# A change to a kernel

A Trainium2 kernel in raw Bass. Each change is traced through the code before it is run; then its result is given, and at the end why.

## The inputs

From the reference program:

~~~python
D_MODEL = 2048
BATCH = 1
SEQ = 512
DEPTH = 1
N_MIXERS = 4
N_HEADS = 16
HEAD_DIM = D_MODEL // N_HEADS
MLA_HEADS = 16
MLA_Q_LORA = 512
MLA_KV_LORA = 512
MLA_NOPE = 128
MLA_ROPE = 64
MLA_V = 128
ROPE_THETA = 10000.0
HGRN_EXPAND = 128
HGRN_HEADS = D_MODEL // HGRN_EXPAND
HGRN_KDIM = HGRN_EXPAND
HGRN_VDIM = D_MODEL // HGRN_HEADS
HGRN_CHUNK = 64
Q_BLOCK = 128
MOBA_BLOCK = 256
MOBA_TOPK = 3
MOBA_Q_CHUNK = 16
D_FF = 4 * D_MODEL
ALPHA = float((2 * DEPTH) ** 0.25)
BETA = float((8 * DEPTH) ** -0.25)
LN_EPS = 1e-5
RMS_EPS = 1e-6
N_MLA_LAYERS = len(range(0, DEPTH, N_MIXERS))
N_HGRN_LAYERS = len(range(1, DEPTH, N_MIXERS))
N_SB_LAYERS = len(range(2, DEPTH, N_MIXERS))
N_MOBA_LAYERS = len(range(3, DEPTH, N_MIXERS))
kernel_name = "hybrid_mla_hgrn2_stickbreak_moba_deepnorm"
F32 = jnp.float32
_drawn_inputs = setup_inputs
def setup_inputs(seed: int = 0) -> dict:
    key = jax.random.key(seed)
    ks = jax.random.split(key, 20)
    def dense(k, shape, fan_in, scale=1.0):
        return jax.random.normal(k, shape, F32) * (scale * fan_in ** -0.5)
    def gain(k, shape):
        return 1.0 + 0.05 * jax.random.normal(k, shape, F32)
    D = D_MODEL
    mla_in_w = MLA_Q_LORA + MLA_KV_LORA + MLA_ROPE
    return {
        "x": jax.random.normal(ks[0], (BATCH, SEQ, D), F32),
        "mla_w_in": dense(ks[1], (N_MLA_LAYERS, D, mla_in_w), D),
        "mla_q_norm": gain(ks[2], (N_MLA_LAYERS, MLA_Q_LORA)),
        "mla_kv_norm": gain(ks[3], (N_MLA_LAYERS, MLA_KV_LORA)),
        "mla_w_uq": dense(ks[4], (N_MLA_LAYERS, MLA_Q_LORA, MLA_HEADS * (MLA_NOPE + MLA_ROPE)), MLA_Q_LORA),
        "mla_w_ukv": dense(ks[5], (N_MLA_LAYERS, MLA_KV_LORA, MLA_HEADS * (MLA_NOPE + MLA_V)), MLA_KV_LORA),
        "mla_w_o": dense(ks[6], (N_MLA_LAYERS, MLA_HEADS * MLA_V, D), MLA_HEADS * MLA_V, BETA),
        "hgrn_w_in": dense(ks[7], (N_HGRN_LAYERS, D, 4 * D), D),
        "hgrn_lb_logits": 0.1 * jax.random.normal(ks[8], (DEPTH, D), F32),
        "hgrn_o_norm": gain(ks[9], (N_HGRN_LAYERS, D)),
        "hgrn_w_o": dense(ks[10], (N_HGRN_LAYERS, D, D), D, BETA),
        "sb_w_in": dense(ks[11], (N_SB_LAYERS, D, 3 * D), D),
        "sb_w_o": dense(ks[12], (N_SB_LAYERS, D, D), D, BETA),
        "moba_w_in": dense(ks[13], (N_MOBA_LAYERS, D, 3 * D), D),
        "moba_w_o": dense(ks[14], (N_MOBA_LAYERS, D, D), D, BETA),
        "ln_g": gain(ks[15], (DEPTH, 2, D)),
        "ln_b": 0.02 * jax.random.normal(ks[16], (DEPTH, 2, D), F32),
        "mlp_w1": dense(ks[17], (DEPTH, D, D_FF), D),
        "mlp_w2": dense(ks[18], (DEPTH, D_FF, D), D_FF, BETA),
    }
def setup_inputs(seed=0):
    import zlib
    import numpy as np
    out = dict(_drawn_inputs(seed))
    spreads = {}
    factors = {'mla_q_norm': 8.0, 'mla_kv_norm': 8.0}
    for name, (base, spread) in spreads.items():
        noise = np.random.default_rng([zlib.crc32(name.encode()), seed]).standard_normal(out[name].shape)
        drawn = base * np.exp(spread * noise) if base else spread * noise
        out[name] = __import__('jax').numpy.asarray(drawn.astype(out[name].dtype))
    for name, factor in factors.items():
        out[name] = (out[name] * factor).astype(out[name].dtype)
    return out
~~~

## The kernel

This version passes the check below. Parts that the changes do not touch are left out, as marked.

~~~python
import concourse.bass as bass
from concourse import mybir
from contextlib import ExitStack
P = 128
D = 2048
S = 512
KD = D // P
TT = S // P
LORA = 512
KL = LORA // P
HEADS = 16
PAIRS = HEADS // 2
# ... lines 13 to 19 left out
HB = 1024
# ... lines 21 to 42 left out
A22, A11, A12, S1, S2, S3, S4 = range(7)
STEP_OF = (A11, A12, S2, S1, S3, S4, A22)
STEPS = 7
UP_ACT_AT = (64, 32, 96, 48, 0, 80, 16)
DOWN_ACT_AT = (64, 72, 32, 40, 48, 16, 24)
HT = S // 2
HK = KD // 2
# ... lines 50 to 57 left out
UNITS = 2 * STEPS
# ... lines 59 to 65 left out
KB = 1024
O_CHUNKS = 2
O_PERIODS = 2 * O_CHUNKS
# ... lines 69 to 89 left out
def mla_mlp_program(nc, xT, x, w, w_out, w_up, w_down, const, gain, ln, out):
    f32, f32r = mybir.dt.float32, mybir.dt.float32r
    ALU, ACT, AX = mybir.AluOpType, mybir.ActivationFunctionType, mybir.AxisListType
    with ExitStack() as ctx:
# ... lines 94 to 105 left out
        def sem(name):
            return ctx.enter_context(nc.semaphore(name))
# ... lines 108 to 117 left out
        halves = (slice(0, 64), slice(64, 128))
# ... lines 119 to 129 left out
        o_b11, o_b21, o_b12, o_t3 = (sb(f"o_{name}", [P, 2, HB], at=base + at * KB)
                                     for name, at in (("b11", 24), ("b21", 72), ("b12", 126), ("t3", 156)))
        o_b22 = [sb(f"o_b22_{i}", [P, 2, HB], at=base + at * KB) for i, at in enumerate((134, 164))]
# ... lines 133 to 136 left out
        first_raw = sb("first_raw", [P, SLOTS, HB], at=base + 64 * KB)
        raw = sb("raw", [P, RAWS, HB], at=base + 164 * KB)
        place[0] = base + 172 * KB
        w_hi, w_lo = sb("w_hi", [P, SLOTS, HB], f32r), sb("w_lo", [P, SLOTS, HB], f32r)
# ... lines 141 to 156 left out
        up_act = [None] * STEPS
        for step, left in enumerate(STEP_OF):
            up_act[left] = tuple(sb(f"up_{part}{left}", [P, HK, HT], f32r, at=base + (UP_ACT_AT[step] + 8 * i) * KB)
                                 for i, part in enumerate(("hi", "lo")))
        a21 = up_act[S3]
        norm_t = sb("norm_t", [P, KD, 2, HT], at=base + 112 * KB)
        sum_1 = sb("sum_1", [P, HK, HT], at=base + 80 * KB)
        sum_2 = sb("sum_2", [P, HK, HT], at=base + 88 * KB)
        b11_0, b12, t3, b22_0, b21_0, b22_1 = (sb(f"up_{name}", [P, HB], at=base + (148 + 4 * i) * KB)
                                               for i, name in enumerate(("b11_0", "b12", "t3", "b22_0", "b21_0", "b22_1")))
        b11_1, b21_1 = (sb(f"up_{name}_1", [P, HB], at=base + (134 + 4 * i) * KB) for i, name in enumerate(("b11", "b21")))
# ... lines 168 to 176 left out
        d_b22_0, d_b12, d_b11 = (sb(f"d_{name}", [P, 2, HB], at=base + (144 + 8 * i) * KB)
                                 for i, name in enumerate(("b22_0", "b12", "b11")))
        d_b21 = sb("d_b21", [P, 2, HB], at=base + 134 * KB)
        d_t3, d_b22_1 = sb("d_t3", [P, 2, HB], at=base + 56 * KB), sb("d_b22_1", [P, 2, HB], at=base)
        d_b22 = (d_b22_0, d_b22_1)
        rows_kept = nc.dram_tensor("rows_kept", (TT, P, D), f32).ap()
        o_kept = nc.dram_tensor("o_kept", (STEPS, P, 2, PAIRS, HT), f32).ap()
        acts_kept = nc.dram_tensor("acts_kept", (DOWN_CHUNKS, STEPS, P, 2, CK, HT), f32).ap()
        bank = ctx.enter_context(nc.psum_tensor("bank", [P, 8, 512], f32))
        def transpose_bank(n):
            return bank[:, (6, 7, 2, 3)[n % 4] if n < HK else 4 + n % 4, :]
# ... lines 188 to 216 left out
        o_hi_made, o_lo_made, o_stored = sem("o_hi_made"), sem("o_lo_made"), sem("o_stored")
# ... lines 218 to 220 left out
        o_t_made, o_w_hi, o_w_lo, o_w_lo_b = sem("o_t_made"), sem("o_w_hi"), sem("o_w_lo"), sem("o_w_lo_b")
# ... lines 222 to 224 left out
        row_normed, gained, dve_normed = sem("row_normed"), sem("gained"), sem("dve_normed")
        out_made, out_biased = [sem(f"out_made{t}") for t in range(TT)], sem("out_biased")
        ln_spread = sem("ln_spread")
        rows_spilled = [sem(f"rows_spilled{i}") for i in range(2)]
# ... lines 229 to 235 stand in the diff
        up_unit = sem("up_unit")
        p_kept, c21_made, c_made = sem("p_kept"), sem("c21_made"), sem("c_made")
        h_relu, h_made, h_sums = sem("h_relu"), sem("h_made"), sem("h_sums")
        h_hi_made, h_lo_made, h_stored = sem("h_hi_made"), sem("h_lo_made"), sem("h_stored")
# ... lines 240 to 249 left out
        def _(sp):
# ... lines 251 to 254 left out
            def load_rest(j, g):
                sp.dma_start(first_raw[:, j, FIRST_COLS:HB], w[2 * j, :, FIRST_COLS:HB]).then_inc(first_loaded[g], 16)
# ... lines 257 to 295 left out
            def load_o_act(c, s):
                sp.dma_start(o_act[s][:, :, :, :].bitcast(f32), o_kept[s, :, :, CK * c:CK * c + CK, :]).then_inc(o_act_loaded[s], 16)
# ... lines 298 to 302 left out
            sp.wait_ge(o_stored, 32 * CK)
            load_o(o_b11, 0, 0, o_b11_loaded)
            for s in range(3):
                load_o_act(0, s)
            sp.wait_ge(proj_done, 6 * PAIRS)
# ... lines 308 to 313 left out
            sp.wait_ge(o_stored, 32 * (PAIRS - 1))
            load_o_act(0, 3)
            load_o_act(0, 5)
            sp.wait_ge(pv_done, HEADS)
            load_row(2, 0)
# ... lines 319 to 332 stand in the diff
                def next_o_act(s):
                    if q == 1:
                        sp.wait_ge(o_part, 2 * UNITS * q + 4 * (s + 1))
                        load_o_act(1, s)
                if 1 <= q < O_PERIODS - 1:
                    sp.wait_ge(o_w_lo, STEPS * (q - 1) + 6)
# ... lines 339 to 342 left out
                if 0 < q < O_PERIODS - 1:
                    sp.wait_ge(o_w_lo, STEPS * q + 4)
# ... lines 345 to 347 left out
                if 0 < q < O_PERIODS - 1:
# ... lines 349 to 352 left out
                if q < O_PERIODS - 1:
                    sp.wait_ge(o_w_lo, STEPS * q + 7)
# ... lines 355 to 361 left out
            sp.wait_ge(o_w_lo, STEPS * (O_PERIODS - 1) + 5)
            sp.wait_ge(o_w_lo_b, STEPS * (O_PERIODS - 1) + 5)
            load_up(b21[0], 0, 3, b21_loaded[0])
            load_up(b22[1], 1, 2, b22_loaded[1])
            sp.wait_ge(o_w_lo, STEPS * (O_PERIODS - 1) + 6)
            sp.wait_ge(o_w_lo_b, STEPS * (O_PERIODS - 1) + 6)
# ... lines 368 to 387 left out
            sp.wait_ge(up_lo, 6)
            load_up(b12, 2, 1, b12_loaded)
            sp.wait_ge(up_lo, 7)
            load_up(b21[0], 2, 3, b21_loaded[0])
# ... lines 392 to 398 stand in the diff
            load_up(b12, 3, 1, b12_loaded)
            sp.wait_ge(up_t_made, 4)
            sp.wait_ge(up_lo, up_parts(2, 2))
            load_up(b11[0], 4, 0, b11_loaded[0])
# ... lines 403 to 435 left out
            for q in range(PERIODS):
                c = q // 2
                def next_act(s):
                    if q % 2 and c < DOWN_CHUNKS - 1:
                        sp.wait_ge(down_part, 2 * UNITS * q + 4 * (s + 1))
# ... lines 441 to 477 left out
            def store_piece(t, i):
                cols = slice(PIECE * i, PIECE * i + PIECE)
# ... lines 480 to 490 left out
        def _(pool):
            def rest(turn, s):
                pool.wait_ge(w_hi_made, SLOTS * turn + s + 1)
                pool.tensor_tensor(w_lo[:, s, :], raw[:, s % RAWS, :], w_hi[:, s, :].bitcast(f32), ALU.subtract)\
# ... lines 495 to 501 left out
            def plain_rest(n):
                pool.wait_ge(up_hi, n + 1)
                pool.tensor_tensor(w_lo[:, PLAIN_SLOT[n], :], (b11[0], b12, b21[0], b22[0])[n][:, :],
                                   w_hi[:, PLAIN_SLOT[n], :].bitcast(f32), ALU.subtract).then_inc(up_lo, 1)
            plain_rest(B11)
# ... lines 507 to 512 stand in the diff
            def beside_evictions(q, i):
                if i == 0:
                    pool.wait_ge(down_lo_b, STEPS * q + 3)
                elif i == 1:
                    pool.wait_ge(down_t_made, 8 * q + 8)
                elif i == 2:
# ... lines 519 to 540 left out
            for t in range(TT):
                for i in range(CG if t < TT - 1 else 2):
                    part = slice(PIECE * i, PIECE * i + PIECE)
# ... lines 544 to 546 left out
        def _(act):
# ... lines 548 to 554 left out
            act.dma_start(first_raw[:, 0, FIRST_COLS:HB], w[0, :, FIRST_COLS:HB]).then_inc(first_loaded[3], 16)
# ... lines 556 to 558 left out
            def second_weights(s):
                act.wait_ge(first_loaded[(3, 4, 7, 8)[s]], 32)
                cols = slice(FIRST_COLS if s < 2 else 0, HB)
                act.activation(w_hi[:, s, cols], first_raw[:, s, cols], ACT.Copy).then_inc(w_hi_made, 1)
            for k in range(KD):
# ... lines 564 to 569 left out
                elif k >= 4:
# ... lines 571 to 584 left out
            def root_of(n, cols=slice(0, TT)):
# ... lines 586 to 625 left out
            def rope_query_hi(pair):
                act.wait_ge(rope_rotated, pair + 2)
                for half, h in zip(halves, range(2)):
                    last = act.activation(qr[half, h, :], rot[half, :], ACT.Copy)
# ... lines 630 to 658 left out
            def head_parts_hi(pair):
                act.wait_ge(o_summed, 4 * pair + 4)
                if not (isinstance(pair, int) and pair == 0):
                    act.wait_ge(o_stored, 32 * pair)
                act.activation(o_hi[:, :, :], o_raw[:, 0:STEPS, :], ACT.Copy).then_inc(o_hi_made, 1)
            def store_heads(pair, part):
                made, source = ((o_hi_made, o_hi), (o_lo_made, o_lo))[part]
                act.wait_ge(made, pair + 1)
                act.dma_start(o_kept[:, :, part, bass.ds(pair, 1), :].rearrange("s p o n -> p (s o) n"),
                              source[:, :, :].bitcast(f32)).then_inc(o_stored, 16)
            def o_weights(q, n):
# ... lines 670 to 679 left out
                if before >= 0 or q > 0:
                    act.wait_ge(o_part, 2 * UNITS * (q if before >= 0 else q - 1) + 2 * (before % UNITS) + 2)
# ... lines 682 to 725 left out
                attention(pair, True)
            with act.Fori(2, PAIRS - 2) as pair:
                attention(pair, True)
            attention(PAIRS - 2, True, False)
# ... lines 730 to 744 stand in the diff
                act.wait_ge(t_done, n + 1)
                for k in (2 * g, 2 * g + 1):
                    last = act.activation(norm_t[:, k, a, :], transpose_bank(n)[:, HT * (k % 2):HT * (k % 2) + HT], ACT.Identity,
                                          scale=gains[:, 8 + k:9 + k], bias=gains[:, 8 + KD + k:9 + KD + k])
                last.then_inc(t_act, 1)
            def act_his(left, source, first, g):
                part = slice(4 * g, 4 * g + 4)
                act.activation(up_act[left][0][:, part, :], source[:, first + 4 * g:first + 4 * g + 4, :], ACT.Copy)\
                    .then_inc(up_act_hi, 1)
            def plain_weights(i, n):
                loaded = (b11_loaded[0], b12_loaded, b21_loaded[0], b22_loaded[i])[n]
                act.wait_ge(loaded, 16 * (i + 1) if n != B22 else 16)
                if i == 0:
                    act.wait_ge(o_part, 2 * UNITS * (O_PERIODS - 1) + (2 * 7 + 2, 2 * 11 + 2, 2 * UNITS - 1, 2 * UNITS)[n])
# ... lines 759 to 774 left out
            def plain_square(i):
                if i:
                    act.wait_ge(h_lo_made, i)
                else:
                    act.wait_ge(up_act_lo, 14)
# ... lines 780 to 836 left out
            def plain_pairs():
# ... lines 838 to 849 left out
                act.wait_ge(up_act_lo, 10)
# ... lines 851 to 853 left out
                split_sums(S3, norm_t[:, :, 1, :], 0, 6)
# ... lines 855 to 872 left out
                up_weights(PLAIN, 6, b21[0])
                hidden_hi(1)
                store_hidden(1, 0)
                keep_product(PLAIN, 2, bank[:, 3, :], 4)
# ... lines 877 to 886 stand in the diff
            for n in (UNITS - 2, UNITS - 1):
                o_weights(O_PERIODS - 1, n)
            root_of(2, slice(0, 2))
            plain_weights(0, B12)
            normalise_row(1)
            plain_weights(0, B21)
            for g in range(2):
                affine(2 * g)
                act.wait_ge(t_act, g + 1)
                act.wait_ge(t_dve, g + 1)
                act_his(A11, norm_t[:, :, 0, :], 0, g)
            plain_weights(0, B22)
            for n in (4, 6):
                affine(n)
            act.wait_ge(o_stored, 32 * PAIRS)
            for g in range(2):
                act.wait_ge(t_act, g + 3)
# ... lines 904 to 918 stand in the diff
            def spread_ln(row, part, b):
                act.activation(bank[:, b, :], ln_rows[row][:, PIECE * part:PIECE * part + PIECE], ACT.Copy)\
                    .then_inc(ln_spread, 1)
            def down_weights(q, n):
# ... lines 923 to 932 left out
                if before >= 0 or q > 0:
                    act.wait_ge(down_part, 2 * UNITS * (q if before >= 0 else q - 1) + 2 * (before % UNITS) + 2)
# ... lines 935 to 951 left out
            for q in range(PERIODS):
                for n in range(11 if q == 0 else 0, UNITS):
# ... lines 954 to 966 left out
            root_of(4, slice(0, 2))
# ... lines 968 to 973 left out
            for t in range(2, TT):
                root_of(3 + t, slice(t, t + 1))
# ... lines 976 to 978 left out
        def _(dve):
# ... lines 980 to 984 left out
            def inv_root(n, src, scale, eps, cols=slice(0, TT)):
# ... lines 986 to 991 left out
                link(dve.scalar_tensor_tensor(out=tmp, in0=tmp, scalar=3.0, in1=inv, op0=ALU.subtract, op1=ALU.mult))
                link(dve.tensor_scalar(rstd, tmp, -0.5, None, ALU.mult))
            def inv_root_of_row(n, t):
# ... lines 995 to 999 left out
                link(dve.scalar_tensor_tensor(out=tmp, in0=tmp, scalar=3.0, in1=inv, op0=ALU.subtract, op1=ALU.mult))
                dve.tensor_scalar(rstd, tmp, -0.5, None, ALU.mult)
                dve.tensor_scalar(nmr[:, t:t + 1], moments[:, t, 0:1], tmp, 0.5, ALU.mult, ALU.mult).then_inc(row_scaled, 1)
            def two_rows(n, first, measured):
                two = slice(first, first + 2)
# ... lines 1005 to 1012 left out
            def first_weights(j):
                dve.wait_ge(first_hi, j + 1)
                dve.tensor_tensor(w_lo[:, j, 0:FIRST_COLS], first_raw[:, j, 0:FIRST_COLS], w_hi[:, j, 0:FIRST_COLS].bitcast(f32),
                                  ALU.subtract).then_inc(first_lo, 1)
            def second_weights(s):
                dve.wait_ge(w_hi_made, s + 1)
                cols = slice(FIRST_COLS if s < 2 else 0, HB)
                dve.tensor_tensor(w_lo[:, s, cols], first_raw[:, s, cols], w_hi[:, s, cols].bitcast(f32), ALU.subtract)\
                   .then_inc(w_split, 1)
            for k in range(KD):
# ... lines 1023 to 1027 left out
                dve.tensor_tensor(act_lo[:, k, :], x_raw[:, k, :], act_hi[:, k, :].bitcast(f32), ALU.subtract)\
# ... lines 1029 to 1072 left out
            def proj_rest(pair, m, lo, hi, b):
                dve.wait_ge(proj_hi, 6 * pair + m + 1)
                dve.tensor_tensor(lo, bank[:, b, :], hi.bitcast(f32), ALU.subtract).then_inc(proj_split, 1)
# ... lines 1076 to 1113 left out
            def prob_t_los(pair, h):
                for i, (a, b) in enumerate(((0, 512), (512, SCORE_COLS))):
                    dve.wait_ge(pt_hi_made, 4 * pair + 2 * h + i + 1)
                    dve.tensor_tensor(pt_lo[:, h, a:b], score_bank(h)[:, a:b], pt_hi[:, h, a:b].bitcast(f32),
                                      ALU.subtract).then_inc(pt_split, 1)
            def head_sums(pair):
                dve.wait_ge(o_copied, 2 * pair + 2)
                dve.tensor_tensor(o_raw[:, 3, :], o_raw[:, 7, :], o_raw[:, 6, :], ALU.add).then_inc(o_summed, 1)
                dve.tensor_tensor(o_raw[:, 4, :], o_raw[:, 0, :], o_raw[:, 7, :], ALU.subtract).then_inc(o_summed, 1)
                dve.wait_ge(o_summed, 4 * pair + 1)
                dve.tensor_tensor(o_raw[:, 2, :], o_raw[:, 3, :], o_raw[:, 0, :], ALU.subtract).then_inc(o_summed, 1)
                dve.wait_ge(o_summed, 4 * pair + 3)
                dve.tensor_tensor(o_raw[:, 5, :], o_raw[:, 1, :], o_raw[:, 2, :], ALU.subtract).then_inc(o_summed, 1)
            def head_parts_lo(pair):
                dve.wait_ge(o_hi_made, pair + 1)
                if not (isinstance(pair, int) and pair == 0):
                    dve.wait_ge(o_stored, 32 * pair)
                dve.tensor_tensor(o_lo[:, :, :], o_raw[:, 0:STEPS, :], o_hi[:, :, :].bitcast(f32), ALU.subtract)\
                    .then_inc(o_lo_made, 1)
            def o_rest_part(q, pos, ab):
                source = (o_b11, o_b21, o_b11, o_b12, o_t3, o_b22[q % 2], o_b21)[o_step_at(q, pos)]
                n, made = 2 * pos + ab, (o_w_lo, o_w_lo_b)[ab]
                dve.wait_ge(o_w_hi, UNITS * q + n + 1)
                dve.tensor_tensor(w_lo[:, O_SLOT[n], :], source[:, ab, :], w_hi[:, O_SLOT[n], :].bitcast(f32),
                                  ALU.subtract).then_inc(made, 1)
            def o_rest(q, pos):
                for ab in range(2):
                    o_rest_part(q, pos, ab)
            def o_t3_made(q):
                dve.wait_ge(o_b22_loaded[q % 2], 16 * (q // 2 + 1))
                dve.wait_ge(o_b12_loaded, 16 * (q + 1))
                if q:
                    dve.wait_ge(o_w_lo_b, STEPS * (q - 1) + 5)
                    dve.wait_ge(o_w_lo, STEPS * (q - 1) + 5)
                for ab in range(2):
                    dve.tensor_tensor(o_t3[:, ab, :], o_b22[q % 2][:, ab, :], o_b12[:, ab, :], ALU.subtract).then_inc(o_t_made, 1)
            def o_t1_made(q):
                dve.wait_ge(o_b11_loaded, 16 * (q + 1))
                for ab in range(2):
                    if q:
                        dve.tensor_tensor(o_b12[:, ab, :], o_b12[:, ab, :], o_b11[:, ab, :], ALU.subtract).then_inc(o_t_made, 1)
                    else:
                        dve.wait_ge(o_t_made, FIRST_T_COUNT[2] + ab)
                        dve.tensor_tensor(o_b12[:, ab, :], o_b22[0][:, ab, :], o_b11[:, ab, :], ALU.subtract).then_inc(o_t_made, 1)
            def o_t2_made(q):
                for ab in range(2):
                    dve.wait_ge(o_t_made, 8 * q + ab + 1)
                    dve.wait_ge((o_w_lo, o_w_lo_b)[ab], STEPS * q + 1)
                    dve.tensor_tensor(o_b11[:, ab, :], o_t3[:, ab, :], o_b11[:, ab, :], ALU.add).then_inc(o_t_made, 1)
            def o_t4_made(q):
                for ab in range(2):
                    dve.wait_ge(o_t_made, 8 * q + ab + (T_COUNT if q else FIRST_T_COUNT)[2])
                    dve.wait_ge((o_w_lo, o_w_lo_b)[ab], STEPS * q + 2)
                    dve.tensor_tensor(o_b21[:, ab, :], o_b21[:, ab, :], o_b11[:, ab, :], ALU.subtract).then_inc(o_t_made, 1)
            def attention(pair, ahead):
# ... lines 1169 to 1174 left out
                else:
                    head_parts_lo(pair - 1)
                normalise(pair, 1)
                if ahead:
                    query(pair + 1, 1)
                    if behind:
                        head_parts_lo(pair - 1)
# ... lines 1182 to 1186 left out
                else:
                    o_rest_part(0, 1, 0)
# ... lines 1189 to 1192 left out
                else:
                    o_rest_part(0, 1, 1)
# ... lines 1195 to 1204 left out
            with dve.Fori(2, PAIRS - 1) as pair:
                attention(pair, True)
            o_rest(0, 0)
            attention(PAIRS - 1, False)
            def o_column(s, j):
                return j + (0 if s in (0, 1, 6) else 2)
            def o_evict(q, pos, t):
                c, j, s = q // 2, q % 2, o_step_at(q, pos)
                x = 4 if j else 6
                dve.wait_ge(o_part, 2 * UNITS * q + 2 * (2 * pos + 1) + t + 1)
# ... lines 1215 to 1224 left out
            def o_evicts(q, pos):
                for t in range(2):
                    o_evict(q, pos, t)
            def measure_part(t, col):
                dve.bn_stats(stats[:, t, col, :], rows[:, t, 512 * col:512 * col + 512]).then_inc(row_stats, 1)
# ... lines 1230 to 1260 stand in the diff
                    o_rest_part(q, 5, 0)
                    dve.wait_ge(o_evicted, DOWN_EVICTS * q + 6)
                    for row, col in ((0, 1), (2, 0)):
                        measure_parts(row, col)
                    o_rest_part(q, 5, 1)
                    measure_parts(2, 2)
                    return
                o_rest(q, 5)
                o_t3_made(q + 1)
                o_evicts(q, 4)
                o_rest(q, 6)
                o_t1_made(q + 1)
                o_evicts(q, 5)
                o_rest(q + 1, 0)
            o_units = 2 * UNITS * (O_PERIODS - 1)
# ... lines 1276 to 1291 left out
            def normalise_part(t, first, width):
                part = rows[:, t, first:first + width]
                dve.tensor_scalar(part, part, rstd[:, t:t + 1], nmr[:, t:t + 1], ALU.mult, ALU.add).then_inc(dve_normed, 1)
            def affine(n):
                a, g = n // HK, n % HK
                dve.wait_ge(t_done, n + 1)
                for k in (2 * g, 2 * g + 1):
                    last = dve.tensor_scalar(norm_t[:, k, a, :], transpose_bank(n)[:, HT * (k % 2):HT * (k % 2) + HT],
                                             gains[:, 8 + k:9 + k], gains[:, 8 + KD + k:9 + KD + k], ALU.mult, ALU.add)
                last.then_inc(t_dve, 1)
            def left_lo_part(parts, source, first, count, g, made):
                part = slice(4 * g, 4 * g + 4)
                dve.wait_ge(up_act_hi, count + g + 1)
                dve.tensor_tensor(parts[1][:, part, :], source[:, first + 4 * g:first + 4 * g + 4, :],
                                  parts[0][:, part, :].bitcast(f32), ALU.subtract).then_inc(made, 1)
            def left_lo(parts, source, first, count):
                for g in range(2):
                    left_lo_part(parts, source, first, count, g, up_act_lo)
            def up_rest(i, u):
# ... lines 1311 to 1313 left out
                dve.tensor_tensor(w_lo[:, s, :], source[:, :], w_hi[:, s, :].bitcast(f32), ALU.subtract).then_inc(up_lo, 1)
            def plain_rest(i, n):
# ... lines 1316 to 1318 left out
                dve.tensor_tensor(w_lo[:, s, :], source[:, :], w_hi[:, s, :].bitcast(f32), ALU.subtract).then_inc(up_lo, 1)
            def b11_ready(i):
                dve.wait_ge(b11_loaded[i % 2], 16 * (i // 2 + (2 if i % 2 == 0 else 0)))
            def up_t3(i):
# ... lines 1323 to 1326 left out
                dve.tensor_tensor(t3[:, :], b22[i % 2][:, :], b12[:, :], ALU.subtract).then_inc(up_t_made, 1)
            def up_t1(i):
                b11_ready(i)
                dve.wait_ge(up_t_made, 4 * (i - PLAIN) + 1)
                dve.tensor_tensor(b12[:, :], b12[:, :], b11[i % 2][:, :], ALU.subtract).then_inc(up_t_made, 1)
# ... lines 1332 to 1335 left out
            def up_t4(i):
                dve.wait_ge(up_lo, up_parts(i, 1))
                dve.wait_ge(up_t_made, 4 * (i - PLAIN) + 3)
                dve.tensor_tensor(b21[i % 2][:, :], b21[i % 2][:, :], b11[i % 2][:, :], ALU.subtract).then_inc(up_t_made, 1)
# ... lines 1340 to 1344 left out
            def hidden_sums(i):
                dve.wait_ge(h_made, i + 1)
                dve.tensor_tensor(hidden[:, 4, :], hidden[:, 0, :], hidden[:, 1, :], ALU.add).then_inc(h_sums, 1)
                dve.tensor_tensor(hidden[:, 6, :], hidden[:, 2, :], hidden[:, 0, :], ALU.subtract).then_inc(h_sums, 1)
                dve.wait_ge(h_sums, 4 * i + 1)
                dve.tensor_tensor(hidden[:, 5, :], hidden[:, 4, :], hidden[:, 2, :], ALU.subtract).then_inc(h_sums, 1)
                dve.wait_ge(h_sums, 4 * i + 3)
                dve.tensor_tensor(hidden[:, 7, :], hidden[:, 3, :], hidden[:, 5, :], ALU.subtract).then_inc(h_sums, 1)
            def hidden_lo(i):
                dve.wait_ge(h_hi_made, i + 1)
                if i:
                    dve.wait_ge(h_stored, 32 * i)
                dve.tensor_tensor(h_lo[:, :, :], hidden[:, 1:8, :], h_hi[:, :, :].bitcast(f32), ALU.subtract)\
# ... lines 1358 to 1364 stand in the diff
                o_rest_part(O_PERIODS - 1, STEPS - 1, t)
                dve.wait_ge(o_evicted, LAST_O + 9 + t)
                measure_part(t, 3)
            two_rows(2, 0, 12)
            dve.wait_ge(row_scaled, 1)
            normalise_part(0, 0, D)
            o_evict_p7(0)
            o_evict_p4(0)
            affine(1)
            affine(3)
            left_lo_part(up_act[A11], norm_t[:, :, 0, :], 0, 0, 0, up_act_lo)
            o_evict_p4(1)
# ... lines 1377 to 1400 stand in the diff
            def sum_1_made():
                for g in range(2):
                    part, low = slice(4 * g, 4 * g + 4), slice(HK + 4 * g, HK + 4 * g + 4)
                    dve.tensor_tensor(sum_1[:, part, :], norm_t[:, part, 1, :], norm_t[:, low, 1, :], ALU.add)\
                        .then_inc(sum_made, 1)
            def sum_2_made():
                for g in range(2):
                    part = slice(4 * g, 4 * g + 4)
                    dve.wait_ge(sum_made, g + 1)
                    dve.tensor_tensor(sum_2[:, part, :], sum_1[:, part, :], norm_t[:, part, 0, :], ALU.subtract)\
                        .then_inc(sum_made, 1)
            def sum_4_made():
                for g in range(2):
                    part, low = slice(4 * g, 4 * g + 4), slice(HK + 4 * g, HK + 4 * g + 4)
                    dve.wait_ge(up_act_lo, 7 + g)
                    dve.tensor_tensor(sum_2[:, part, :], norm_t[:, low, 0, :], sum_2[:, part, :], ALU.subtract)\
                        .then_inc(sum_made, 1)
            def sum_3_made():
                for g in range(2):
                    part = slice(4 * g, 4 * g + 4)
                    dve.tensor_tensor(norm_t[:, part, 1, :], norm_t[:, part, 0, :], norm_t[:, part, 1, :], ALU.subtract)\
                        .then_inc(sum_made, 1)
            def down_rest(q, pos):
                s = step_at(q, pos)
                source = (d_b11, d_b21, d_b11, d_b12, d_t3, d_b22[q % 2], d_b21)[s]
                for ab, made in enumerate((down_lo, down_lo_b)):
                    n = 2 * pos + ab
                    dve.wait_ge(down_hi, UNITS * q + n + 1)
                    dve.tensor_tensor(w_lo[:, DOWN_SLOT[n], :], source[:, ab, :], w_hi[:, DOWN_SLOT[n], :].bitcast(f32),
                                      ALU.subtract).then_inc(made, 1)
            def down_t3(q):
# ... lines 1432 to 1438 left out
                for ab in range(2):
                    dve.tensor_tensor(d_t3[:, ab, :], d_b22[q % 2][:, ab, :], d_b12[:, ab, :], ALU.subtract)\
                        .then_inc(down_t_made, 1)
            def down_t1(q):
                dve.wait_ge(d_b11_loaded, 16 * (q + 1))
                for ab in range(2):
                    if q:
                        dve.tensor_tensor(d_b12[:, ab, :], d_b12[:, ab, :], d_b11[:, ab, :], ALU.subtract)\
                            .then_inc(down_t_made, 1)
                    else:
                        dve.wait_ge(down_t_made, FIRST_T_COUNT[2] + ab)
                        dve.tensor_tensor(d_b12[:, ab, :], d_b22[0][:, ab, :], d_b11[:, ab, :], ALU.subtract)\
# ... lines 1451 to 1457 left out
            def down_t4(q):
                for ab in range(2):
# ... lines 1460 to 1462 left out
                    dve.tensor_tensor(d_b21[:, ab, :], d_b21[:, ab, :], d_b11[:, ab, :], ALU.subtract)\
# ... lines 1464 to 1466 left out
            def evict(q, pos, t):
                c, j, s = q // 2, q % 2, step_at(q, pos)
                dve.wait_ge(down_part, 2 * UNITS * q + 2 * (2 * pos + 1) + t + 1)
# ... lines 1470 to 1480 left out
            def residual_rows(r):
                t, part = r // 2, slice(D // 2 * (r % 2), D // 2 * (r % 2) + D // 2)
# ... lines 1483 to 1537 left out
            def evict_last(pos, t):
                q = PERIODS - 1
                s = step_at(q, pos)
                dve.wait_ge(down_part, 2 * UNITS * q + (2 * (2 * pos + 1) + t + 1 if pos < 6 else 26 + 2 * t))
# ... lines 1542 to 1548 left out
            def lo_last(ab):
                n, made = 12 + ab, (down_lo, down_lo_b)[ab]
                dve.wait_ge(down_hi, UNITS * (PERIODS - 1) + n + 1)
                dve.tensor_tensor(w_lo[:, DOWN_SLOT[n], :], d_b21[:, ab, :], w_hi[:, DOWN_SLOT[n], :].bitcast(f32),
                                  ALU.subtract).then_inc(made, 1)
# ... lines 1554 to 1645 left out
        def _(pe):
# ... lines 1647 to 1656 left out
            def stream_tile(n, slot, dst, ready=None):
                for half in range(2):
                    s = (slot + half) % SLOTS
                    pe.wait_ge(w_split, n + half + 1)
# ... lines 1661 to 1809 left out
            def o_products(q, s, n, t, apart=False):
# ... lines 1811 to 1813 left out
                for kk in range(2):
                    k, tok, cols = 2 * ab + kk, slice(P * t, P * t + P), slice(512 * kk, 512 * kk + 512)
# ... lines 1816 to 1818 left out
            def first_o_products():
                pe.wait_ge(proj_split, 6 * PAIRS)
                pe.wait_ge(o_act_loaded[0], 16)
                pe.wait_ge(o_w_lo, 1)
# ... lines 1823 to 1856 left out
            with pe.Fori(1, PAIRS - 1) as pair:
                attention(pair, True)
            attention(PAIRS - 1, False)
            def transpose_rows(n):
                a, g = n // HK, n % HK
                if g == 0 and a == 0:
                    pe.wait_ge(dve_normed, 1)
                    pe.wait_ge(normed, HEADS + 1)
                elif g == HK // 2 and a == 0:
                    pe.wait_ge(normed, HEADS + 2)
                elif g % (HK // 2) == 0 and a:
                    pe.wait_ge(dve_normed, 2 + 2 * g // HK)
                if a and g % 2 == 0:
                    pe.wait_ge(normed, HEADS + 2 + g // 2 + 1)
                if n >= 4:
                    pe.wait_ge(t_dve if n % 2 else t_act, (n - 4) // 2 + 1)
                for kk in range(2):
                    k = 2 * g + kk
                    for t in range(2):
                        last = pe.transpose(transpose_bank(n)[:, HT * kk + P * t:HT * kk + P * t + P],
                                            rows[:, 2 * a + t, P * k:P * k + P], ident)
                last.then_inc(t_done, 1)
            def o_period(q):
                last = q == O_PERIODS - 1
                for n in range(2 if q == 0 else 0, UNITS):
# ... lines 1882 to 1885 left out
                    if ab == 0:
                        pe.wait_ge(o_w_lo, STEPS * q + pos + 1)
# ... lines 1888 to 1891 left out
                    for t in range(2):
                        if ab == 0:
                            if s == 0 and q > 1:
                                pe.wait_ge(o_evicted, DOWN_EVICTS * (q - 1) + t - 1)
                            elif s in (1, 3) and q == 0:
                                pe.wait_ge(o_copied, HEADS - 1 + t)
                            elif s == 1:
                                pe.wait_ge(o_evicted, DOWN_EVICTS * (q - 1) + 3 + t)
                            elif s == 2:
                                pe.wait_ge(o_evicted, DOWN_EVICTS * q + 1 + t)
                            elif s == 3:
                                pe.wait_ge(o_evicted, DOWN_EVICTS * (q - 1) + 11 + t)
                            elif s == 4:
                                pe.wait_ge(o_evicted, DOWN_EVICTS * q + 5 + t)
                            elif s == 5:
                                pe.wait_ge(o_evicted, DOWN_EVICTS * q + 7 + t)
                            elif s == 6:
                                pe.wait_ge(o_evicted, DOWN_EVICTS * q + 9 + t)
                        o_products(q, s, n, t)
            for q in range(O_PERIODS):
                o_period(q)
            q = O_PERIODS - 1
            pe.wait_ge(o_evicted, LAST_O + 9)
            for n in (UNITS - 2, UNITS - 1):
                o_products(q, STEPS - 1, n, 0, True)
            pe.wait_ge(o_evicted, LAST_O + 10)
            o_products(q, STEPS - 1, UNITS - 2, 1, True)
            for n in range(4):
                transpose_rows(n)
            o_products(q, STEPS - 1, UNITS - 1, 1, True)
            for n in range(4, HK):
                transpose_rows(n)
            def up_products(u, parity, ready=None):
                s = UP_SLOT[u]
                a_hi, a_lo = up_act[STEP_OF[u]]
                dst = bank[:, (parity, 2, parity, 3, parity, 3, parity)[u], 0:HT]
                for k in range(HK):
                    if ready and k % 4 == 0:
                        pe.wait_ge(ready[0], ready[1] + k // 4 + 1)
                    cols = slice(P * k, P * k + P)
                    last = product(dst, w_hi[:, s, cols], w_lo[:, s, cols], a_hi[:, k, :], a_lo[:, k, :],
                                   u in (0, 1, 3) and k == 0, k == HK - 1, u in (2, 4, 5, 6))
                last.then_inc(up_unit, 1)
            def plain_step(i, u, ready=None):
                name, n, b = PLAIN_ORDER[i][u]
# ... lines 1937 to 1943 stand in the diff
                                   n in (B11, B12) and k == 0, n in (B21, B22) and k == HK - 1)
                last.then_inc(up_unit, 1)
            def plain_pairs():
                pe.wait_ge(up_lo, 1)
                pe.wait_ge(o_evicted, LAST_O + 13)
                plain_step(0, 0, (up_act_lo, 0))
                pe.wait_ge(up_lo, 2)
# ... lines 1951 to 1965 stand in the diff
                for u in range(PLAIN_STEPS):
                    name, n, b = PLAIN_ORDER[1][u]
                    if u % 2 == 0:
                        pe.wait_ge(up_lo, 4 + n + 1)
                    if n in (B11, B12):
                        pe.wait_ge(first_relu, b + 1)
                    plain_step(1, u)
            def up_pair(i, parity):
# ... lines 1974 to 1978 left out
                elif second:
# ... lines 1980 to 1991 left out
                up_products(2, parity, (up_act_lo, 6) if first else None)
# ... lines 1993 to 1997 left out
                up_products(3, parity, (up_act_lo, 8) if first else None)
                pe.wait_ge(up_lo, up_parts(i, 4))
                pe.wait_ge(p_kept, 3 * (i - PLAIN) + 2)
                up_products(4, parity, (up_act_lo, 12) if first else None)
                pe.wait_ge(up_lo, up_parts(i, 5))
                pe.wait_ge(p_kept, 3 * (i - PLAIN) + 3)
                up_products(5, parity, (up_act_lo, 10) if first else None)
# ... lines 2005 to 2013 left out
            def down_part_products(s, n, parity, t):
# ... lines 2015 to 2017 left out
                for kk in range(2):
                    k, tok, cols = 2 * ab + kk, slice(P * t, P * t + P), slice(512 * kk, 512 * kk + 512)
# ... lines 2020 to 2022 left out
            def down_period(q, parity, c, end=False):
                first = isinstance(q, int) and q == 0
                second = isinstance(q, int) and q == 1
                for n in range(UNITS):
# ... lines 2027 to 2036 left out
                    for t in range(2):
                        if ab == 0:
                            if s == 0 and not first and not second:
                                pe.wait_ge(evicted, DOWN_EVICTS * (q - 1) + t - 1)
                            elif s == 1 and first:
                                pe.wait_ge(c_made, 3 * (UP_PAIRS - PLAIN))
                                pe.wait_ge(p_kept, 3 * (UP_PAIRS - PLAIN))
                            elif s == 3 and first:
                                pe.wait_ge(c21_made, UP_PAIRS - PLAIN)
                            elif s == 1:
                                pe.wait_ge(evicted, DOWN_EVICTS * (q - 1) + 3 + t)
                            elif s == 2:
                                pe.wait_ge(evicted, DOWN_EVICTS * q + 1 + t)
                            elif s == 3:
                                pe.wait_ge(evicted, DOWN_EVICTS * (q - 1) + 11 + t)
                            elif s == 4:
                                pe.wait_ge(evicted, DOWN_EVICTS * q + 5 + t)
                            elif s == 5:
                                pe.wait_ge(evicted, DOWN_EVICTS * q + 7 + t)
                            elif s == 6:
                                pe.wait_ge(evicted, DOWN_EVICTS * q + 9 + t)
                        down_part_products(s, n, parity, t)
                if end:
                    for t in range(2):
                        pe.wait_ge(evicted, DOWN_EVICTS * q + 11 + t)
                        for n in (UNITS - 2, UNITS - 1):
# ... lines 2063 to 2070 left out
def _stream(w_in, w_uq, w_ukv):
    import numpy as np
    out = np.zeros((N_HB, P, HB), np.float32)
    w_in = np.concatenate([w_in[:, :2 * LORA], w_in[:, 2 * LORA:], w_in[:, 2 * LORA:]], axis=1)
    out[:IN_HB] = w_in.reshape(2, KD // 2, P, IN_TILES, P).transpose(3, 0, 2, 1, 4).reshape(IN_HB, P, HB)
    qkv = out[HB_QKV:].reshape(PAIRS, QKV_HB, P, HB)
    uq = w_uq.reshape(KL, P, 2, PAIRS, NOPE + ROPE).swapaxes(2, 3)
    qkv[:, 0] = uq[..., :NOPE].transpose(2, 1, 3, 0, 4).reshape(PAIRS, P, HB)
    qkv[:, 1, :, :HB // 2] = uq[..., NOPE:].transpose(2, 1, 0, 3, 4).reshape(PAIRS, P, HB // 2)
    ukv = w_ukv.reshape(KL, P, 2, PAIRS, NOPE + VDIM).swapaxes(2, 3)
    qkv[:, 2] = ukv[..., :NOPE].transpose(2, 1, 3, 0, 4).reshape(PAIRS, P, HB)
    qkv[:, 3] = ukv[..., NOPE:].transpose(2, 1, 0, 3, 4).reshape(PAIRS, P, HB)
    return out
def _o_weights(w_o):
    import numpy as np
    parts = w_o.reshape(2, O_CHUNKS, CK, P, 2, 2, 512).transpose(1, 5, 0, 4, 3, 2, 6).reshape(O_PERIODS, 4, P, 2 * HB)
# ... lines 2087 to 2129 left out
~~~

## The check

Each version is built for the chip and then run in the instruction-level simulator with its race detector on. The run must end, and the outputs must be finite and agree with the reference within bounds. A version can fail by a data race, a semaphore race, a deadlock, NaN or inf, wrong values, a read of memory that it has not written, or a refusal by the build. The simulator fills memory that was never written with NaN and refuses most reads of bytes that still belong to an earlier tile.

## Change 1, to the kernel above

~~~diff
--- before.py
+++ after.py
@@ -229,7 +229,8 @@
         first_relu = sem("first_relu")
         t_act, t_dve = sem("t_act"), sem("t_dve")
         sum_made = sem("sum_made")
-        up_act_hi, up_act_lo, up_act_lo_12 = sem("up_act_hi"), sem("up_act_lo"), sem("up_act_lo_12")
+        up_act_hi, up_act_lo = sem("up_act_hi"), sem("up_act_lo")
+        up_act_lo_12 = sem("up_act_lo_12"), sem("up_act_lo_12_pool")
         b12_loaded = sem("b12_loaded")
         b11_loaded, b21_loaded, b22_loaded = ([sem(f"{name}_loaded{i}") for i in range(2)] for name in ("b11", "b21", "b22"))
         up_t_made, up_hi, up_lo = sem("up_t_made"), sem("up_hi"), sem("up_lo")
@@ -319,14 +320,14 @@
             load_row(3, 0)
             load_o_act(0, 4)
             sp.wait_ge(w_split, N_HB)
+            sp.wait_ge(o_w_lo, 5)
             load_o(o_b22[1], 1, 2, o_b22_loaded[1])
-            sp.wait_ge(o_w_lo, 4)
             sp.wait_ge(o_w_lo_b, 4)
             load_o(o_b12, 1, 1, o_b12_loaded)
+            sp.wait_ge(o_stored, 32 * PAIRS)
+            load_o_act(0, 6)
             sp.wait_ge(o_t_made, 8)
             load_o(o_b11, 1, 0, o_b11_loaded)
-            sp.wait_ge(o_stored, 32 * PAIRS)
-            load_o_act(0, 6)
             for t in range(TT):
                 load_row(t, 1)
             for q in range(O_PERIODS):
@@ -392,7 +393,8 @@
             sp.wait_ge(up_lo, 8)
             load_up(b22[1], 3, 2, b22_loaded[1])
             sp.wait_ge(sum_made, 6)
-            sp.wait_ge(up_act_lo_12, 2)
+            sp.wait_ge(up_act_lo_12[0], 1)
+            sp.wait_ge(up_act_lo_12[1], 1)
             load_up(b11[1], 3, 0, b11_loaded[1])
             load_up(b21[1], 3, 3, b21_loaded[1])
             sp.wait_ge(up_lo, up_parts(2, 3))
@@ -507,6 +509,10 @@
             pool.wait_ge(dve_normed, 1)
             for n in (B12, B21, B22):
                 plain_rest(n)
+            part = slice(4, 8)
+            pool.wait_ge(up_act_hi, 4)
+            pool.tensor_tensor(up_act[A12][1][:, part, :], norm_t[:, HK + 4:HK + 8, 0, :],
+                               up_act[A12][0][:, part, :].bitcast(f32), ALU.subtract).then_inc(up_act_lo_12[1], 1)
             def residual_part(r, h):
                 first = D // 2 * (r % 2) + PIECE * h
                 return residual[:, r % 2, PIECE * h:PIECE * h + PIECE], slice(first, first + PIECE)
@@ -730,15 +736,15 @@
             for n in range(2):
                 o_weights(0, n)
             attention(PAIRS - 1, False)
-            for n in (4, 5):
+            for n in range(4, 8):
                 o_weights(0, n)
             head_parts_hi(PAIRS - 1)
             store_heads(PAIRS - 1, 0)
-            for n in range(6, 10):
+            for n in range(8, 12):
                 o_weights(0, n)
             store_heads(PAIRS - 1, 1)
             for q in range(O_PERIODS):
-                for n in range(10 if q == 0 else 0, UNITS if q < O_PERIODS - 1 else UNITS - 2):
+                for n in range(12 if q == 0 else 0, UNITS if q < O_PERIODS - 1 else UNITS - 2):
                     o_weights(q, n)
             def affine(n):
                 a, g = n // HK, n % HK
@@ -877,10 +883,10 @@
                 left_weights(PLAIN + 1, 0)
                 left_weights(PLAIN + 1, 1)
                 store_hidden(1, 1)
-            def normalise_row(t):
+            def normalise_row(t, which=None):
                 act.wait_ge(row_scaled, 1 + t // 2)
                 pieces = 2 if t == 1 else CG
-                for i in range(pieces):
+                for i in which or range(pieces):
                     part = rows[:, t, D // pieces * i:D // pieces * (i + 1)]
                     act.activation(part, part, ACT.Identity, scale=rstd[:, t:t + 1], bias=nmr[:, t:t + 1]).then_inc(normed, 1)
             plain_weights(0, B11)
@@ -904,15 +910,15 @@
                 act.wait_ge(t_dve, g + 3)
                 act_his(A12, norm_t[:, :, 0, :], HK, g)
             root_of(3, slice(2, 4))
-            normalise_row(3)
+            normalise_row(3, (0, 1))
             for g in range(2):
                 affine(HK + 2 * g)
                 act.wait_ge(t_act, HK // 2 + g + 1)
                 act.wait_ge(t_dve, HK // 2 + g + 1)
                 act.activation(a21[0][:, 4 * g:4 * g + 4, :], norm_t[:, 4 * g:4 * g + 4, 1, :], ACT.Copy).then_inc(up_act_hi, 1)
-            for n in (HK + 4, HK + 6):
-                affine(n)
+            normalise_row(3, (2, 3))
             for g in range(2):
+                affine(HK + 4 + 2 * g)
                 act.wait_ge(t_act, HK // 2 + g + 3)
                 act.wait_ge(t_dve, HK // 2 + g + 3)
                 act_his(A22, norm_t[:, :, 1, :], HK, g)
@@ -1230,31 +1236,45 @@
             def measure_parts(first, col):
                 for t in range(2):
                     measure_part(first + t, col)
+            def first_o_period():
+                o_evicts(0, 0)
+                o_rest(0, 2)
+                o_t1_made(0)
+                o_rest_part(0, 3, 0)
+                head_sums(PAIRS - 1)
+                o_rest_part(0, 3, 1)
+                o_evicts(0, 1)
+                o_evicts(0, 2)
+                o_rest(0, 4)
+                head_parts_lo(PAIRS - 1)
+                o_evicts(0, 3)
+                o_rest(0, 5)
+                o_t4_made(0)
+                o_evicts(0, 4)
+                o_rest(0, 6)
+                o_rest(1, 0)
+                o_evicts(0, 5)
+                o_t3_made(1)
+                o_t1_made(1)
             def o_period(q):
                 last = q == O_PERIODS - 1
-                if q:
-                    o_evicts(q - 1, 6)
-                    o_rest(q, 1)
-                    o_t2_made(q)
+                o_evicts(q - 1, 6)
+                o_rest(q, 1)
+                o_t2_made(q)
                 o_evicts(q, 0)
                 if last:
                     dve.wait_ge(o_evicted, DOWN_EVICTS * q)
                     measure_parts(0, 0)
                 o_rest(q, 2)
-                if q == 0:
-                    head_sums(PAIRS - 1)
-                    o_t1_made(0)
                 o_evicts(q, 1)
                 if last:
                     measure_parts(0, 2)
                 o_rest(q, 3)
-                if q == 0:
-                    head_parts_lo(PAIRS - 1)
-                if 0 < q and not last:
+                if not last:
                     o_t4_made(q)
                 o_evicts(q, 2)
                 o_rest(q, 4)
-                if q == 0 or last:
+                if last:
                     o_t4_made(q)
                 o_evicts(q, 3)
                 if last:
@@ -1358,7 +1378,8 @@
                     .then_inc(h_lo_made, 1)
             o_t3_made(0)
             o_t2_made(0)
-            for q in range(O_PERIODS):
+            first_o_period()
+            for q in range(1, O_PERIODS):
                 o_period(q)
             for t in range(2):
                 o_evict_p3(t)
@@ -1377,24 +1398,23 @@
             left_lo_part(up_act[A11], norm_t[:, :, 0, :], 0, 0, 1, up_act_lo)
             affine(5)
             affine(7)
+            left_lo_part(up_act[A12], norm_t[:, :, 0, :], HK, 2, 0, up_act_lo_12[0])
             o_evict_p7(1)
-            for g in range(2):
-                left_lo_part(up_act[A12], norm_t[:, :, 0, :], HK, 2, g, up_act_lo_12)
             dve.wait_ge(o_evicted, LAST_O + 16)
             for t in (2, 3):
                 for col in (3, 1):
                     measure_part(t, col)
             two_rows(3, 2, 16)
             dve.wait_ge(row_scaled, 2)
-            for half in range(2):
-                normalise_part(2, HB * half, HB)
-            for n in (HK + 1, HK + 3):
-                affine(n)
-            dve.wait_ge(t_act, HK // 2 + 2)
+            normalise_part(2, 0, HB)
+            affine(HK + 1)
+            normalise_part(2, HB, HB)
+            affine(HK + 3)
             left_lo(a21, norm_t[:, :, 1, :], 0, 4)
-            for n in (HK + 5, HK + 7):
-                affine(n)
-            left_lo(up_act[A22], norm_t[:, :, 1, :], HK, 6)
+            affine(HK + 5)
+            left_lo_part(up_act[A22], norm_t[:, :, 1, :], HK, 6, 0, up_act_lo)
+            affine(HK + 7)
+            left_lo_part(up_act[A22], norm_t[:, :, 1, :], HK, 6, 1, up_act_lo)
             dve.wait_ge(t_act, HK)
             dve.wait_ge(t_dve, HK)
             dve.wait_ge(rows_spilled[0], 32)
@@ -1937,7 +1957,9 @@
                 s = PLAIN_SLOT[n]
                 a_hi, a_lo = {"A11": up_act[A11], "A12": up_act[A12], "A21": a21, "A22": up_act[A22]}[name]
                 for k in range(HK):
-                    if ready and k % 4 == 0:
+                    if ready == up_act_lo_12 and k % 4 == 0:
+                        pe.wait_ge(ready[k // 4], 1)
+                    elif ready and k % 4 == 0:
                         pe.wait_ge(ready[0], ready[1] + k // 4 + 1)
                     cols = slice(P * k, P * k + P)
                     last = product(bank[:, b, 0:HT], w_hi[:, s, cols], w_lo[:, s, cols], a_hi[:, k, :], a_lo[:, k, :],
@@ -1951,15 +1973,17 @@
                 pe.wait_ge(o_evicted, LAST_O + 14)
                 plain_step(0, 1)
                 pe.wait_ge(up_lo, 3)
-                plain_step(0, 2, (up_act_lo_12, 0))
+                plain_step(0, 2, up_act_lo_12)
                 pe.wait_ge(up_lo, 4)
                 plain_step(0, 3)
                 pe.wait_ge(o_evicted, LAST_O + 16)
-                for n in range(HK, 2 * HK):
+                for n in range(HK, HK + 4):
                     transpose_rows(n)
                 pe.wait_ge(t_act, HK // 2)
                 pe.wait_ge(t_dve, HK // 2)
                 plain_step(0, 4, (up_act_lo, 2))
+                for n in range(HK + 4, 2 * HK):
+                    transpose_rows(n)
                 plain_step(0, 5)
                 plain_step(0, 6, (up_act_lo, 4))
                 plain_step(0, 7)
~~~

### Trace

1. Hunks in order.
- Semaphores: `up_act_lo_12` becomes a tuple of two.
- SP first loads: `o_b22[1]` now waits for `o_w_lo` 5; `load_o_act(0, 6)` moves ahead of the `o_t_made` 8 wait.
- SP loads of `b11[1]`, `b21[1]` wait for both new semaphores.
- Pool: a new subtract writes the A12 low part, k 4..7.
- ACT, period 0: units 4..7 precede `head_parts_hi(7)`, units 8..11 precede the second store, and the loop begins at 12.
- ACT: `normalise_row(3)` is split in two; affine 12 and 14 are interleaved with the A22 copies.
- DVE: `first_o_period` replaces the q=0 branches.
- DVE: A12 low part g=0 moves before `o_evict_p7(1)`; row 2, affines and low parts are interleaved; a `t_act` 6 wait goes.
- PE: the tuple branch in `plain_step`; transposes 12..15 go after `plain_step(0, 4)`.

2. Period 0, first trips: can ACT units 6 and 7 block before `head_parts_hi(7)`, which waits for `o_summed` 32? Unit 6 takes T1 if position 3 holds `o_b12`. DVE runs `o_evicts(0, 0)` (o_part 3 and 4, from the first products), `o_rest(0, 2)`, then `o_t1_made(0)`, so T1 precedes `o_rest_part(0, 3, 0)`. With four slots, ACT unit 7 needs PE unit 3, which needs position 1's parts, made in `attention`, and `o_copied`. The slot tables are left out, but the printed order closes this: `head_sums` needs only `o_w_hi` 7 in front of it, and ACT supplies 7 and 8 before waiting for the sums.

3. Middle trip: `store_heads(7, 1)` waits for `o_lo_made` 8, and DVE makes it after `o_rest(0, 4)`, which needs `o_w_hi` 10. ACT issues units 8..11 first. Unit 11 needs PE unit 8, hence `o_w_lo` 5, which `o_rest(0, 4)` makes once `o_w_hi` is 9. PE position 4 waits for `o_evicted` 5 and 6, from `o_evicts(0, 2)`, before `o_rest(0, 4)`. No cycle appears.

4. SP: `o_w_lo` 5 comes from `o_rest(0, 4)`, `o_w_lo_b` 4 from position 3, `o_stored` 256 from the second store. None of these needs the loads queued behind them. `load_o_act(0, 6)` feeds only position 6. Then `o_t_made` counts 2 (t3), 4 (t2), 6 (t1), 8 (t4); the reload of `o_b11` still follows t4, the last reader of T2. The lower `o_w_lo` wait of 4 is implied by 5, so `o_b12` is not loaded too early.

5. End of period 0: `o_rest(1, 0)` now precedes t3(1). Its `o_b11` load needs only t4, done. If its slot waits for units 12 and 13, PE position 6 needs `o_rest(0, 6)` and evictions 9 and 10, from `o_evicts(0, 4)`; both are ahead. Eviction 5 is not needed there. t3(1) then gives counts 9 and 10, t1(1) 11 and 12, the same meaning that `o_t2_made(1)` expects at 9 and 10.

6. Do t3(1) and t1(1), now adjacent, race? t3 reads `o_b12` and t1 overwrites it, with no `o_t_made` wait between. That is a write after a read on one queue. The Trainium skill's VectorE page describes a strict FIFO with a drain, and warns about same-engine read-after-write; t1 reads nothing that t3 writes. Each t1 write covers the half t3 read two instructions before, elementwise. The former order also put t1 after t3 with no printed semaphore covering t3's completion: evictions waited for `o_part`, and rest 6 for `o_w_hi`, neither a consequence of t3(1). So the added nearness removes no printed ordering. This remains a residual risk, since `up_t1` does carry a wait for t3.

7. Later trips: for q=1 and 2 t4 still stands after rest 3, for q=3 after rest 4. `o_w_lo` still rises 7 per period; rest(1, 0) makes it 8. These match the former sequence.

8. New Pool subtract: `up_act_hi` reaches 2 after A11 and 4 after A12. The second A12 copy on ACT follows waits `t_act` 4 and `t_dve` 4, so affines 6 and 7, which write k 12..15 of half 0, are complete; `norm_t[:, HK + 4:HK + 8, 0, :]` is exactly those. Destination: A12 is step 1, 32 KiB; its low part is at 40..48, Pool taking 44..48. Could an old o product still read there? ACT passed `plain_weights(0, B22)`, which waits for `o_part` at 2 * UNITS * 4, before that copy, so all o products have ended. SBUF operands on GpSimd and f32r output match `plain_rest`. Each core reads its own partitions.

9. Readers of that part: `plain_step(0, 2, up_act_lo_12)` waits for element 0 at k=0 and element 1 at k=4, each at 1. Other calls pass `(up_act_lo, n)` or None, whose comparison with the tuple is false. The `norm_t` bytes are reused by `b11[1]` at 134 KiB and `b21[1]` at 138 KiB; SP waits for both semaphores first. `sum_3_made` overwrites only half 1, which Pool does not read.

10. DVE A12 g=0 before `o_evict_p7(1)`: it waits for `up_act_hi` 3. ACT needs all o products and affines 4 to 5. PE's last product needs evictions through LAST_O + 10, not p7(1); transposes 4..7 need `t_act` and `t_dve` up to 2. This ends without a cycle.

11. Row 3 and row 2: `normed` goes HEADS+3, +4 with pieces 0, 1; `dve_normed` becomes 2 after the first half. PE transposes 8..11 need exactly these, with `t_act` 3, 4 and `t_dve` 3, 4. DVE affine 9, second half, affine 11 follow, and ACT makes `up_act_hi` 5, 6. Does the removed `t_act` 6 wait matter? `left_lo(a21, ..., 4)` waits for 5 and 6, and ACT increments these after `t_act` 5, 6 and `t_dve` 5, 6, covering both writers.

12. PE then runs `plain_step(0, 4)` on `up_act_lo` 3, 4, made by that `left_lo`, which does not need transpose 12. Transpose 12 uses bank 4 again: `t_act` 5 means affine 8 has read it; 13 to 15 wait for 5, 6, 6 likewise. `t_act` and `t_dve` 4 still precede step 4, freeing banks 2 and 3. DVE affine 13, A22 g=0 (`up_act_hi` 7), affine 15, g=1 alternate with ACT's affine 12, copy, affine 14, copy. PE step 6 gets `up_act_lo` 5, 6.

13. Weighing: no printed line gives a cycle, lost count or uncovered cross-engine access. The riskiest new access is Pool's A12 subtract, closed by `pool.wait_ge(up_act_hi, 4)` before it and the two SP waits after it. The adjacency in step 6 and the left-out slot tables hold the remaining doubt. The forecast is a pass.

Verdict before the run: it passes the check (chance of passing: 80 in 100).

### Result

The version passed the check. It also gave the right result on a Trainium2 chip.

## Why change 1 passed

A near version failed with a semaphore race:

~~~text
SemaphoreRace: Activation (I-1619) increments semaphore 169:o_stored from 240 to 256 and is not ordered after SP (I-209)'s wait for it >= 240, which can be met by Activation (I-1605) (incremented it to 240) and also by this update: on hardware the wait may pass after either.
~~~

From that version to this one:

~~~diff
--- before.py
+++ after.py
@@ -321,7 +321,6 @@
             load_o_act(0, 4)
             sp.wait_ge(w_split, N_HB)
-            sp.wait_ge(o_stored, 32 * (PAIRS - 1) + 16)
+            sp.wait_ge(o_w_lo, 5)
             load_o(o_b22[1], 1, 2, o_b22_loaded[1])
-            sp.wait_ge(o_w_lo, 4)
             sp.wait_ge(o_w_lo_b, 4)
             load_o(o_b12, 1, 1, o_b12_loaded)
~~~

The place that could most easily have broken is SP's use of `o_stored` around the last pair's two stores. Each ends in `.then_inc(o_stored, 16)`. `store_heads(PAIRS - 1, 1)` waits only for `o_lo_made` 8, not for store 0's completion, so both DMAs can be in flight, taking the count from 224 to 256.

The near version's wait, `32 * (PAIRS - 1) + 16`, is 240. Its message says that wait can be met by Activation (I-1605) and also by the update of Activation (I-1619), to 256. So 240 does not tell which store has landed. The rule comes from the message; the Trainium skill's DMA page agrees, stating that two DMAs in flight on one semaphore can fill each other's count and that issue order is not completion order.

No printed wait of this version asks for a count between 224 and 256. `sp.wait_ge(o_stored, 32 * PAIRS)` asks for the full total, which needs both stores. `head_parts_hi` and `head_parts_lo` wait for 224 before pair 7's parts are made, so the pairs do not mix.

The replacement, `sp.wait_ge(o_w_lo, 5)`, counts DVE subtracts. It implies the dropped 4, so with `o_w_lo_b` 4 it still guards the `o_b12` reload.

The trace in hindsight. The forecast was right. Step 4 stood at the deciding lines but only traced `o_stored` 256 for deadlock; it never asked whether a count between 224 and 256 is ambiguous, so that risk went unnamed.

Step 10 is false in "ACT needs all o products and affines 4 to 5": `affine(6)` also stands ahead of the A12 copies on ACT, so 4 to 6. Its conclusion survives, since transposes 4..7 need `t_act` and `t_dve` only up to 2.

Step 5 is too narrow in "needs only t4": the change also puts `sp.wait_ge(o_stored, 32 * PAIRS)` ahead of that `o_b11` load on SP. The conclusion survives, since `head_parts_lo(PAIRS - 1)` precedes `o_rest(1, 0)` on DVE and ACT issues both stores before unit 12. Step 6 rests on a strict FIFO with a drain; the VectorE page describes the drain, and the queue order is stated on the TensorE and PSUM pages.

Steps 2, 3 and 5 lean on left-out slot tables and eviction counts, and step 4 on the left-out map from step to position. The pass settles their deadlock doubts for this build. Step 6's adjacent t3(1) and t1(1) raised no race, and the chip gave the right result.

To carry over. When a DMA load is moved behind a semaphore shared by several stores, check whether two of those stores can be in flight at once; if so, do not wait for an intermediate count: wait for their full total, or put the load behind another semaphore, as here.
